# A change to a kernel

A Trainium2 kernel in raw Bass. Each change is traced through the code before it is run; then its result is given, and at the end why.

## The inputs

From the reference program:

~~~python
D_MODEL = 1024
BATCH = 1
SEQ = 512
DEPTH = 2
CHUNK = 64
D_MIX = D_MODEL
A_WIDTH = D_MIX // 4
A_HEADS = 4
A_HEAD_DIM = A_WIDTH // A_HEADS
A_BLOCK = 128
POOL_WINDOWS = (2, 4, 8, 16)
B_WIDTH = D_MIX // 4
B_GROUP_DIM = B_WIDTH // len(POOL_WINDOWS)
C_WIDTH = D_MIX - A_WIDTH - B_WIDTH
C_HEADS = 8
C_HEAD_DIM = C_WIDTH // C_HEADS
ROPE_BASE = 10000.0
IN_COLS = 2 * A_WIDTH + B_WIDTH + 4 * C_WIDTH
D_FF = ((8 * D_MODEL // 3 + 127) // 128) * 128
CONV_WIDTH = 3
EPS = 1e-6
DEPTH_2 = 1
D_RNN = D_MODEL // 2
RNN_BLOCKS = 8
RNN_BLOCK = D_RNN // RNN_BLOCKS
CONV_WIDTH_2 = 4
LRU_C = 8.0
N_HEADS = 8
HEAD_DIM = 64
N_KV = 2
REP = N_HEADS // N_KV
D_ATT = N_HEADS * HEAD_DIM
CMP_LEN = 32
CMP_STRIDE = 16
CMP_HIDDEN = 256
SLC_BLOCK = 64
SLC_TOPK = 16
WINDOW = 512
Q_BLOCK = 64
D_FF_2 = 4 * D_MODEL
NEG = -1e30
FORCED = 1e4
_drawn_inputs = setup_inputs
def setup_inputs(seed=0):
    out = dict(first_inputs(seed))
    for name, value in second_inputs(seed + 1).items():
        if name != "x":
            out[name + "_2"] = value
    return out
def setup_inputs(seed=0):
    import zlib
    import numpy as np
    out = dict(_drawn_inputs(seed))
    spreads = {}
    factors = {'a_vnorm_g': 5.748, 'lru_ba_2': 56.751, 'lru_bx_2': 25.725, 'cmp_pos_k_2': 8.0}
    for name, (base, spread) in spreads.items():
        noise = np.random.default_rng([zlib.crc32(name.encode()), seed]).standard_normal(out[name].shape)
        drawn = base * np.exp(spread * noise) if base else spread * noise
        out[name] = __import__('jax').numpy.asarray(drawn.astype(out[name].dtype))
    for name, factor in factors.items():
        out[name] = (out[name] * factor).astype(out[name].dtype)
    return out
~~~

## The kernel

This version passes the check below. Parts that the changes do not touch are left out, as marked.

~~~python
import numpy as np
import concourse.bass as bass
from concourse import mybir
from contextlib import ExitStack
F32 = mybir.dt.float32
F32R = mybir.dt.float32r
ALU = mybir.AluOpType
ACT = mybir.ActivationFunctionType
AX = mybir.AxisListType
P = 128
S = 512
D = 1024
KT = D // P
LAYERS = 2
NT = S // P
DFF = 2816
GRP = 2 * P
NG = DFF // GRP
# ... lines 19 to 24 left out
SLABW = 2048
RING = 3
ADA_SLABS = 24
# ... lines 28 to 33 left out
CMP0 = Q0 + 2
WO2 = CMP0 + 4
FF0 = WO2 + 4
SLABS = FF0 + 2 * NG2
# ... lines 38 to 46 left out
PC_RCONV = PC_POSTMLP + 8
# ... lines 48 to 53 left out
PC_N = PC_POS + 32
N_CMP = 31
CMPC = 34
KKW = 16 * CMPC + 16
# ... lines 58 to 66 left out
C1_KEEP = 2 * P
# ... lines 68 to 102 left out
    for first in range(2):
# ... lines 104 to 118 left out
def build(nc, weights, ada, params, xin, wsT, bsb_in, bw_in, cst1, cst2, gatew, w2k, w2v_in, lruw, yout):
    ctx = ExitStack()
    with ctx:
# ... lines 122 to 130 left out
        def sem(name):
            return ctx.enter_context(nc.semaphore(name))
        x = keep("x", [P, KT, S])
        xh = keep("xh", [P, KT, S], F32R)
        xl = keep("xl", [P, KT, S], F32R)
        wh = keep("wh", [P, RING, SLABW], F32R)
        raw_at = top[0]
        raw = keep("raw", [P, RING, SLABW])
        wl = at("wl", [P, RING, SLABW], F32R, raw_at)
        prm = keep("prm", [P, PC_N])
        keep1 = keep("keep1", [P, C1_KEEP])
        mod = keep("mod", [P, 48])
        silu_c = keep("silu_c", [P, KT])
        eps = keep("eps", [P, 1])
        std = keep("std", [P, S])
# ... lines 146 to 220 left out
        qc = keep("qc", [P, 2, S])
        gg = keep("gg", [P, 4, S])
        cx = keep("cx", [P, 4, S])
        big = top[0]
        rr = at("rr", [P, 4, S], F32, big)
        ii = at("ii", [P, 4, S], F32, big + 8192)
        mm = at("mm", [P, 4, S], F32, big + 16384)
        kkh = at("kkh", [P, 2, 2, KKW], F32R, big + 24576)
        kkl = at("kkl", [P, 2, 2, KKW], F32R, big + 24576 + size([P, 2, 2, KKW]))
# ... lines 230 to 234 left out
        adab_tail = at("adab_tail", [P, ADA_SLABS - LAYERS * NG, KT, GRP], F32, big)
# ... lines 236 to 241 left out
        ab2 = at("ab2", [P, 2, S], F32, ff_at + 28672)
        assert ff_at + 32768 <= big
        ps = ctx.enter_context(nc.psum_tensor("ps", [P, 8, S], F32))
        def bank(b):
# ... lines 246 to 255 stand in the diff
        silu_c_ready = sem("silu_c_ready")
        lru_exp = sem("lru_exp")
        lru_step = sem("lru_step")
        sq_ready, sq_used = sem("sq_ready"), sem("sq_used")
# ... lines 260 to 284 left out
        ada_loaded, ada_done, ada_evac = sem("ada_loaded"), sem("ada_done"), sem("ada_evac")
# ... lines 286 to 289 left out
        zeroed = sem("zeroed")
        gwh_ready, gw_split = sem("gwh_ready"), sem("gw_split")
        proj2_evac = sem("proj2_evac")
        dup_ready, kkh_ready, kk_split = sem("dup_ready"), sem("kkh_ready"), sem("kk_split")
        gate_ready, gates_sig, gates_ready = sem("gate_ready"), sem("gates_sig"), sem("gates_ready")
        hbias_ready, hid_ready = sem("hbias_ready"), sem("hid_ready")
# ... lines 296 to 299 left out
        decay_ready, aa_ready, uu_ready, scan_ready, rnn_ready = (sem("decay_ready"), sem("aa_ready"), sem("uu_ready"),
                                                              sem("scan_ready"), sem("rnn_ready"))
# ... lines 302 to 305 left out
        sq4_ready, sq4_used, std4_ready, rstd4_ready = sem("sq4_ready"), sem("sq4_used"), sem("std4_ready"), sem("rstd4_ready")
        nt4_ready, nh4_ready, nl4_ready = sem("nt4_ready"), sem("nh4_ready"), sem("nl4_ready")
# ... lines 308 to 316 left out
        vector_counts = (ada_evac, gv_ready, ada_summed, up_scaled, conv_done, ffn_added, sc_done, a_ready, act_split, y2_added, act2_split, ab_ready)
        def past(eng, s, n):
            eng.wait_ge(s, n + 1)
        def col(i, n=1):
            return prm[:, i:i + n] if isinstance(i, int) else prm[:, bass.ds(i, n)]
# ... lines 322 to 335 left out
        def _(sp):
            def load(n, s):
                sp.wait_ge(slab_used, n + 1)
                sp.dma_start(raw[:, s, :], cols_dram(n)).then_inc(raw_loaded[s], 16)
# ... lines 340 to 348 left out
            with sp.Fori(1, SLABS // RING) as i:
                for s in range(RING):
                    load(i * RING + s, s)
            for n in range(SLABS // RING * RING, SLABS):
# ... lines 353 to 356 left out
            sp.wait_ge(stored, 16 * KT)
        @block.gpsimd
        def _(pool):
            pool.memset(kpad[:, :, :, :], 0.0).then_inc(kpad_zero, 1)
# ... lines 361 to 367 stand in the diff
                low(n, n % RING)
        @block.tensor
        def _(pe):
            pe.sem_inc(slab_used, RING)
            for s in tensor_counts:
                pe.sem_inc(s, 1)
# ... lines 374 to 377 left out
            def slab_fm(n, s, b0, fresh=None, half=None, kts=tuple(range(KT)), start=True, stop=True):
# ... lines 379 to 382 left out
                for m, i in order:
# ... lines 384 to 387 left out
                    last = product(bank(b0 + m), wh[:, s, w], wl[:, s, w], xh[:, kt, :], xl[:, kt, :],
# ... lines 389 to 393 left out
            def slab_tm(n, s, b0):
                pe.wait_ge(slab_split, n + 1)
                for i in range(NT):
                    out = ps[:, b0 + i // 2, (i % 2) * GRP:(i % 2 + 1) * GRP]
                    tok = slice(i * P, (i + 1) * P)
                    for kt in range(KT):
                        w = slice(kt * GRP, (kt + 1) * GRP)
                        last = product(out, xh[:, kt, tok], xl[:, kt, tok], wh[:, s, w], wl[:, s, w], kt == 0, kt == KT - 1)
# ... lines 402 to 406 left out
            def sum_added(nk, th, buf):
                pe.wait_ge(sq_added, th * (KT - 2) + (KT - 2))
                pe.matmul(bank(7), ones, std[:, :], start=True, stop=False)
                pe.wait_ge(sq_ready, nk * KT + KT)
                pe.matmul(bank(7), ones, buf[:, 1, :], start=False, stop=True).then_inc(sum_done, 1)
            def ada_part(a):
                past(pe, ada_summed, a + 1)
                past(pe, ada_evac, a)
                for m in range(2):
# ... lines 416 to 422 stand in the diff
                    if c in fm_slabs:
                        pe.wait_ge(fm_evac, l * len(fm_slabs) + fm_slabs.index(c) + 1)
                    else:
                        pe.wait_ge(tm_evac, l * len(tm_slabs) + tm_slabs.index(c) + 1)
                for c in range(W_IN):
# ... lines 428 to 433 left out
                    if c == 0:
                        past(pe, ada_evac, l * NG)
# ... lines 436 to 441 left out
                    if c in (5, 7):
                        src, o = (q, 0) if c == 5 else (k, 4)
# ... lines 444 to 446 left out
                        for i in range(4):
                            if o:
                                pe.wait_ge(rope_part, l * 8 + i + 1)
                            pe.matmul(bank(4 + i), rot, src[:, i, :], start=True, stop=True).then_inc(rot_ready, 1)
# ... lines 451 to 529 left out
                def down(j, par, n, s):
# ... lines 531 to 533 left out
                    for o in range(KT):
                        if o >= 3:
                            past(pe, ffn_added, l * 8 * NG + j * 8 + o - 2)
                        for kt in range(2):
                            w = slice(kt * D + o * P, kt * D + o * P + P)
                            last = product(bank(4 + o % 3), wh[:, s, w], wl[:, s, w], ah[:, par, kt, :], al[:, par, kt, :],
# ... lines 540 to 542 left out
                ada_part(l * NG)
                with pe.Fori(0, (NG - 1) // 2) as it:
                    for v in range(2):
# ... lines 546 to 548 left out
                        down(it * 2 + v, v, n + 2, (MLP0 + 4) % RING)
                        ada_part(l * NG + j)
                down(NG - 1, 0, n0 + (LAYER_SLABS - 1), (LAYER_SLABS - 1) % RING)
            past(pe, ada_evac, LAYERS * NG)
# ... lines 553 to 560 stand in the diff
                if evacs[c]:
                    pe.wait_ge(proj2_evac, evacs[c])
                if c in (5, 6):
                    pe.wait_ge(cx_done, 2 * (c - 4))
                if c == 2:
# ... lines 566 to 577 stand in the diff
                    pe.wait_ge(cx_done, 4)
                    for i in range(4):
                        if c == 5:
                            pe.wait_ge(kk_split, i + 1)
# ... lines 582 to 587 stand in the diff
                for kt in range(KT):
                    last = product(ps[:, 4, i * 24:(i + 1) * 24], xh[:, kt, tok], xl[:, kt, tok], gwh[:, kt, :], gwl[:, kt, :],
                                   kt == 0, kt == KT - 1)
            last.then_inc(gate_ready, 1)
            pe.wait_ge(proj2_evac, 6)
            pe.wait_ge(sig_ready, 8)
            for kv in range(2):
                for part in range(2):
                    n = CMP0 + 2 * kv + part
                    s = n % RING
                    pe.wait_ge(slab_split, n + 1)
                    for a8 in range(8):
                        a = part * 8 + a8
                        mh = kkh[:, kv, :, 2 * a:2 * a + 16 * (CMPC - 1) + 1:16]
                        ml = kkl[:, kv, :, 2 * a:2 * a + 16 * (CMPC - 1) + 1:16]
                        for m in range(2):
                            w = slice(a8 * GRP + m * P, a8 * GRP + m * P + P)
# ... lines 605 to 611 stand in the diff
                            pe.matmul(bank(0), ones, rr[:, i, :], start=(i == 0), stop=(i == 3)).then_inc(sq4_used, 1)
            pe.wait_ge(gates_sig, 1)
            for m in range(2):
                for g in range(2):
                    last = pe.matmul(ps[:, 4, 0:N_CMP], w2kp[:, m, g, :], hid[:, 0, m, g, 0:N_CMP],
                                     start=(m == 0 and g == 0), stop=(m == 1 and g == 1))
            last.then_inc(kcv_ready, 1)
            pe.wait_ge(hid_ready, 8)
            for g in range(2):
# ... lines 621 to 625 left out
            pe.wait_ge(std4_ready, 1)
            def attend(r, first):
                def scores(U):
                    g, v = U // 9, U % 9
                    past(pe, sc_done, r * 18 + U - 2 if U >= 3 or not first else 0)
                    if v < 8:
                        i = v % 4
                        w = (i + 1) * P
                        pe.matmul(ps[:, U % 3, 0:w], qc[:, g, i * P:(i + 1) * P], ksw[:, v // 4, 0:w], start=True,
                                  stop=True).then_inc(s2_done, 1)
                    else:
                        for i in range(NT):
                            last = pe.matmul(ps[:, U % 3, i * 32:i * 32 + N_CMP], qc[:, g, i * P:(i + 1) * P], kcT[:, 0:N_CMP],
                                             start=True, stop=True)
                        last.then_inc(s2_done, 1)
                def turn(U):
                    v = U % 9
                    pe.wait_ge(p_ready, r * 18 + U + 1)
                    past(pe, pt_evac, r * 18 + U - 2 if U >= 3 or not first else 0)
# ... lines 645 to 652 left out
                if not first:
# ... lines 654 to 682 left out
            with pe.Fori(1, 4) as r:
# ... lines 684 to 689 left out
            for i in range(4):
                pe.wait_ge(sq4_ready, 4 + i + 1)
                pe.matmul(bank(7), ones, sqb2[:, i % 2, :], start=(i == 0), stop=(i == 3)).then_inc(sq4_used, 1)
# ... lines 693 to 704 left out
            def down2(g, par, n, s):
# ... lines 706 to 708 left out
                for o in range(KT):
                    if o >= 4:
                        past(pe, y2_added, g * 8 + o - 3)
                    for kt in range(2):
                        w = slice(kt * D + o * P, kt * D + o * P + P)
                        last = product(bank(2 + o % 4), wh[:, s, w], wl[:, s, w], ah2[:, par, kt, :], al2[:, par, kt, :],
# ... lines 715 to 717 left out
            with pe.Fori(0, (NG2 - 1) // 3) as it:
# ... lines 719 to 721 left out
                    down2(it * 3 + v, v, n + 1, (FF0 + 2 + 2 * v) % RING)
            down2(NG2 - 1, (NG2 - 1) % 3, SLABS - 1, (SLABS - 1) % RING)
            sum_added(8, 6, sqb2)
        @block.scalar
# ... lines 726 to 733 stand in the diff
            def used(n):
                act.wait_ge(slab_used, n + 1 + RING)
            def ahead(c, base, thirds):
                high(base + c + RING, (c + RING) % RING, thirds + (c + RING) // RING)
            def square(nk, i, buf, src, alone=None, th=None):
# ... lines 739 to 742 left out
                act.activation(buf[:, i % 2, :], src[:, i, :], ACT.Square).then_inc(sq_ready, 1)
            def root(alone=None, th=None):
# ... lines 745 to 748 left out
                act.activation(std[:, :], bank(7), ACT.Sqrt, bias=eps[:, :], scale=1.0 / D).then_inc(std_ready, 1)
            def highs(sk, buf, shift):
                for i in range(KT):
                    act.wait_ge(nt_ready, (sk - 2 * LAYERS) * KT + i + 1)
                    act.activation(xh[:, i, :], buf[:, i % 2, :], ACT.Identity, bias=mod[:, shift + i:shift + i + 1])\
# ... lines 754 to 760 stand in the diff
            act.wait_ge(eps_set, 1)
            high(0, 0, 0)
            for i in range(KT):
# ... lines 764 to 770 stand in the diff
                n0 = l * LAYER_SLABS
                n3 = l * (LAYER_SLABS // RING)
                for i in range(KT):
                    high_x(i, col(l * PC_LN + (PC_L + i)))
                high(n0 + 2, 2, n3)
                root(th=l * 2)
                for c in range(W_IN):
# ... lines 778 to 784 left out
                    if c == 1:
                        act.wait_ge(rt_done, l + 1)
                        act.activation(rtok[:, :], ps[:, 7, 0:NT], ACT.Copy).then_inc(rt_ready, 1)
                        act.wait_ge(rt_ready, l + 1)
                    if c in (1, 2, 7, 8):
                        for i in range(NT):
                            src = ps[:, b0 + i // 2, (i % 2) * GRP:(i % 2 + 1) * GRP]
                            dst = va[:, i, :] if c == 1 else xb[:, i, :] if c == 2 else vr[:, i, (c - 7) * GRP:(c - 6) * GRP]
                            last = act.activation(dst, src, ACT.Gelu_apprx_tanh if c == 1 else ACT.Copy, scale=rtok[:, i:i + 1])
# ... lines 794 to 798 left out
                    if c == 1:
                        act.wait_ge(tm_evac, l * 4 + 1)
                        for i in range(NT):
                            last = act.activation(ya[:, i // 2, (i % 2) * GRP:(i % 2 + 1) * GRP], va[:, i, :], ACT.Square, accum_out=vss[:, 0, i:i + 1])
                        last.then_inc(vss_ready, 1)
                        act.wait_ge(vss_ready, l + 1)
                        act.activation(vss[:, 1, :], vss[:, 0, :], ACT.Sqrt, bias=eps[:, :], scale=1.0 / GRP).then_inc(vstd_ready, 1)
                    ahead(c, n0, n3)
                act.wait_ge(tables_loaded, 16 * 3)
                act.activation(bw_cur[:, :, :].rearrange("p a b -> p (a b)"), cols(bw_f, l * 256, 256), ACT.Copy).then_inc(bw_ready, 1)
                for g in range(4):
                    act.wait_ge(pool_ready, l * 4 + g + 1)
                    h = slice(HD * (g % 2), HD * (g % 2) + HD)
                    act.activation(pooled[h, g // 2, :], ps[h, g, :], ACT.Copy).then_inc(pooled_ready, 1)
                for j in range(2):
                    act.wait_ge(ya_ready, l * 2 + j + 1)
                    act.activation(xh[:, j, :], ya[:, j, :], ACT.Copy).then_inc(mix_hi, 1)
                for j in range(2):
                    act.wait_ge(yb_ready, l * 2 + j + 1)
                    act.activation(xh[:, 2 + j, :], bank(4 + j), ACT.Copy, scale=col(l * PC_LN + (PC_L + 10 + j))).then_inc(mix_hi, 1)
                act.wait_ge(kpad_zero, 1)
                with act.Fori(0, 2) as it:
                    act.wait_ge(rope_done, l * 8 + 8)
                    for p in range(2):
# ... lines 823 to 826 left out
                        act.activation(vcur[:, p, :, :], vr[:, :, bass.ds(it * (2 * P) + p * P, P)], ACT.Copy).then_inc(staged, 1)
                    for p in range(2):
                        for hh in range(2):
                            h = slice(HD * hh, HD * hh + HD)
                            act.wait_ge(pv_done, l * 8 + it * 4 + (2 * p + hh + 4))
                            act.activation(y_f[h, bass.ds(it * (2 * S) + p * S, S)], ps[h, 6 + hh, :], ACT.Copy).then_inc(y_evac, 1)
                for t in range(2):
                    act.wait_ge(gr_ready, l * 4 + t + 1)
                    act.activation(ya[:, t, :], ya[:, t, :], ACT.Sqrt).then_inc(gsd_ready, 1)
                for t in range(2):
                    act.wait_ge(yc_ready, l * 4 + t + 3)
                    act.activation(gsq[:, t, :], y[:, 2 * t + 1, :], ACT.Square).then_inc(gsq_ready, 1)
                for turn, i in enumerate(turn_order):
                    if turn == 2:
                        for t in range(2):
                            act.wait_ge(gr_ready, l * 4 + t + 3)
                            act.activation(gsq[:, t, :], gsq[:, t, :], ACT.Sqrt).then_inc(gsd_ready, 1)
                    act.wait_ge(gm_ready, l * 4 + turn + 1)
                    act.activation(xh[:, 4 + i, :], y[:, i, :], ACT.Copy).then_inc(mix_hi, 1)
# ... lines 846 to 864 left out
                def conv_tap(r, j):
                    c = l * PC_CONVN + j * 16 + (PC_CONV + r * 4)
                    past(act, up_scaled, l * 4 * NG + j * 4 + r + 1)
                    act.activation(cv[:, r, :], upb[:, r, :], ACT.Identity, bias=col(c + 3), scale=col(c + 2)).then_inc(cv_init, 1)
                def mlp_step(j, base, thirds, c, par):
# ... lines 870 to 880 left out
                    for r in range(2):
                        past(act, a_ready, l * 2 * NG + j * 2 + r + 1)
                        act.activation(ah[:, par, r, :], ab[:, r, :], ACT.Copy).then_inc(ah_ready, 1)
                mlp_step(0, n0, n3, MLP0, 0)
                with act.Fori(0, (NG - 1) // 2) as it:
# ... lines 886 to 896 left out
            for dst, src in ((t2[:, :], cst2), (gw[:, :, :], gatew), (w2kp[:, :, :, :], w2k), (w2v[:, :, :], w2v_in),
                             (lru[:, :, :, :], lruw)):
                act.dma_start(dst, src).then_inc(tables2_loaded, 16)
            for t in range(ADA_SLABS - LAYERS * NG):
                act.dma_start(adab_tail[:, t, :, :].rearrange("p k c -> p (k c)"), ada[LAYERS * NG + t, :, :]).then_inc(ada_loaded, 16)
# ... lines 902 to 905 left out
            act.wait_ge(tables2_loaded, 16 * 5)
            act.activation(gwh[:, :, :], gw[:, :, :], ACT.Copy).then_inc(gwh_ready, 1)
            highs(4, nt2, shift=0)
            high(B2 + 2, (B2 + 2) % RING, (B2 + 2) // RING)
# ... lines 910 to 916 stand in the diff
                b0 = 2 * (c % 2)
                for m in range(2):
                    if c == 0:
                        last = act.activation(kcv[:, m, :], bank(b0 + m), ACT.Copy)
                    elif c == 1:
                        last = act.activation(ksw[:, m, :], bank(b0 + m), ACT.Copy)
                    elif c == 2:
                        last = act.activation(vv[:, 2 * m:2 * m + 2, :], ps[:, b0 + m, :].rearrange("p (i d) -> p i d", i=2), ACT.Copy)
                    elif c in (3, 4):
                        i = 2 * (c - 3) + m
                        act.activation(cx[:, i, :], bank(b0 + m), ACT.Identity, bias=col(PC_RCONV + 5 * i + 4),
                                       scale=col(PC_RCONV + 5 * i + 3)).then_inc(cx_init, 1)
                    elif c in (5, 6):
                        last = act.activation(gg[:, 2 * (c - 5) + m, :], bank(b0 + m), ACT.Gelu_apprx_tanh)
                    else:
                        last = act.activation(q2[:, 2 * (c - 7) + m, :], bank(b0 + m), ACT.Copy, scale=-HD ** -0.5)
# ... lines 933 to 938 stand in the diff
                            act.activation(kkh[0:HD, kv, g, 0:S], ps[0:HD, 4 + 2 * kv + g, :], ACT.Copy)
                            act.activation(kkh[HD:P, kv, g, 0:S - 1], ps[HD:P, 4 + 2 * kv + g, 1:S], ACT.Copy)
                            act.activation(kkh[:, kv, g, S:S + 31:2], col(PC_POS + 16 * kv, 16), ACT.Copy).then_inc(kkh_ready, 1)
                if c in (5, 6):
                    for i in range(4):
                        act.wait_ge(lru_ready, 4 * (c - 5) + i + 1)
                        act.activation((rr, ii)[c - 5][:, i, :], bank(4 + i), ACT.Sigmoid, bias=col((PC_BA, PC_BX)[c - 5] + i))\
                           .then_inc(sig_ready, 1)
                if c == 6:
                    act.wait_ge(sig_ready, 8)
                    act.wait_ge(lru_step, 15)
                    for i in range(4):
                        act.activation(mm[:, i, :], rr[:, i, :], ACT.Tanh, scale=lru_c[:, 5, i:i + 1]).then_inc(th_ready, 1)
                    act.wait_ge(th_ready, 4)
                    for i in range(4):
                        act.activation(rr[:, i, :], rr[:, i, :], ACT.Exp, scale=lru_c[:, 4, i:i + 1]).then_inc(decay_ready, 1)
                    for i in range(4):
                        act.activation(mm[:, i, :], mm[:, i, :], ACT.Sqrt, scale=-1.0).then_inc(sqrt_ready, 1)
# ... lines 957 to 976 stand in the diff
                act.wait_ge(hbias_ready, 2 * kv + 2)
                for m in range(2):
                    for g in range(2):
                        act.activation(hid[:, kv, m, g, 0:N_CMP], ps[:, 2 + 4 * kv + m, g * CMPC:g * CMPC + N_CMP],
                                       ACT.Gelu_apprx_tanh, bias=hbias[:, 2 * kv + m:2 * kv + m + 1]).then_inc(hid_ready, 1)
            act.wait_ge(kcv_ready, 1)
            act.activation(kcT[:, 0:N_CMP], ps[:, 4, 0:N_CMP], ACT.Copy).then_inc(kcv_evac, 1)
# ... lines 984 to 990 stand in the diff
                    act.activation(qc[h, g, :], cols(q2_f[h, :], r * S, S), ACT.Copy)
                    act.activation(tsl[:, g, :], alibi, ACT.Copy, scale=cols(slopes, r + 4 * g, 1)).then_inc(staged2, 1)
                def exps(U):
                    past(act, sc_done, r * 18 + U + 1)
                    if U % 9 < 8:
                        w = (U % 9 % 4 + 1) * P
                        act.activation(pb[:, U % 3, 0:w], pb[:, U % 3, 0:w], ACT.Exp, bias=soft[:, 0, U:U + 1], scale=-1.0,
                                       accum_out=soft[:, 1, U:U + 1]).then_inc(exp_done, 1)
                    else:
                        act.activation(pb[:, U % 3, 0:P], pb[:, U % 3, 0:P], ACT.Exp, scale=-1.0).then_inc(exp_done, 1)
                def keep_turned(U):
# ... lines 1002 to 1004 left out
                    if v < 8:
                        i = v % 4
                        act.activation(pt[:, v // 4, 0:i + 1, i * P:(i + 1) * P],
                                       ps[:, 3 + U % 3, 0:(i + 1) * P].rearrange("p (j t) -> p j t", t=P), ACT.Copy)\
                           .then_inc(pt_evac, 1)
                    else:
                        act.activation(ptc[0:N_CMP, :], ps[0:N_CMP, 3 + U % 3, :], ACT.Copy).then_inc(pt_evac, 1)
                past(act, s2_done, r * 18)
                past(act, sc_done, r * 18)
                stage(0)
                for U in range(18):
# ... lines 1016 to 1021 stand in the diff
                        head_out(r - 1, 1)
                    if U == 14:
                        head_out(r, 0)
                keep_turned(16)
                keep_turned(17)
            def head_out(r, g):
                h = slice(HD * g, HD * g + HD)
                act.wait_ge(values_used, r * 6 + 3 * g + 6)
                act.activation(cols(att_f[h, :], r * S, S), ps[h, 6 + g, :], ACT.Copy).then_inc(att_evac, 1)
            attend(0, True)
            with act.Fori(1, 4) as r:
# ... lines 1033 to 1035 left out
            for i in range(4):
                if i >= 2:
                    act.wait_ge(sq4_used, 4 + i - 1)
                act.activation(sqb2[:, i % 2, :], att[:, i, :], ACT.Square).then_inc(sq4_ready, 1)
            act.wait_ge(sq4_used, 8)
            act.wait_ge(rstd4_ready, 1)
            act.activation(std[:, :], bank(7), ACT.Sqrt, bias=eps[:, :], scale=2.0 / D).then_inc(std4_ready, 1)
            for i in range(4):
                act.wait_ge(nt4_ready, 4 + i + 1)
                act.activation(xh[:, 4 + i, :], nt2[:, i % 2, :], ACT.Copy).then_inc(nh4_ready, 1)
            for w in range(4):
                n = WO2 + w
                used(n)
                for m in range(2):
                    act.activation(ymix[:, 2 * w + m, :], bank(2 * (w % 2) + m), ACT.Copy).then_inc(y_ready, 1)
# ... lines 1051 to 1053 left out
                if w < 3:
                    after(n)
# ... lines 1056 to 1061 left out
            after(FF0 - 1)
            def relu_step(g, n, thirds, n_s, par):
# ... lines 1064 to 1068 left out
                for r in range(2):
                    past(act, rl_ready, g * 2 + r + 1)
                    act.activation(ah2[:, par, r, :], rl[:, r, :], ACT.Square).then_inc(ah2_ready, 1)
                if n_s is not None:
                    high(n + RING, n_s, thirds)
            relu_step(0, FF0, (FF0 + RING) // RING, FF0 % RING, 0)
            with act.Fori(0, (NG2 - 1) // 3 - 1) as it:
                for v in range(3):
# ... lines 1077 to 1080 left out
                    high(n + 1 + RING, (c + 1) % RING, it * 2 + (c + 1 + RING) // RING)
            for g in range(NG2 - 3, NG2):
                n = FF0 - 1 + 2 * g
                relu_step(g, n, (n + RING) // RING, n % RING if n + RING < SLABS else None, g % 3)
                used(n + 1)
                after(n + 1)
            for i in range(KT):
                past(act, y2_added, 8 * NG2 - 8 + i + 1)
                square(8, i, sqb2, ymix, th=6)
            root(th=6)
        @block.vector
        def _(dve):
# ... lines 1093 to 1099 stand in the diff
            def lru_op(ins):
                step[0] += 1
                ins.then_inc(lru_step, 1)
                dve.wait_ge(lru_step, step[0])
# ... lines 1104 to 1116 left out
            def add_square(nk, th, i, buf):
                dve.wait_ge(sq_ready, nk * KT + i + 1)
                if i == 1:
                    ins = dve.tensor_tensor(std[:, :], buf[:, 0, :], buf[:, 1, :], ALU.add)
                else:
                    dve.wait_ge(sq_added, th * (KT - 2) + i - 1)
                    ins = dve.tensor_tensor(std[:, :], std[:, :], buf[:, i % 2, :], ALU.add)
                ins.then_inc(sq_added, 1)
            def inverse(nk):
                dve.wait_ge(std_ready, nk + 1)
                dve.reciprocal(rstd[:, :], std[:, :]).then_inc(rstd_ready, 1)
                dve.wait_ge(rstd_ready, nk + 1)
            def low_x(sk, gain):
                for i in range(KT):
                    dve.wait_ge(nh_ready, sk * KT + i + 1)
                    dve.scalar_tensor_tensor(xl[:, i, :], x[:, i, :], gain(i), xh[:, i, :].bitcast(F32), ALU.mult, ALU.subtract)\
                       .then_inc(nl_ready, 1)
            def normalise(nk, sk, buf, gain, shift):
                inverse(nk)
                def low(i):
                    dve.wait_ge(nh_ready, sk * KT + i + 1)
                    dve.scalar_tensor_tensor(xl[:, i, :], buf[:, i % 2, :], mod[:, shift + i:shift + i + 1],
                                             xh[:, i, :].bitcast(F32), ALU.add, ALU.subtract).then_inc(nl_ready, 1)
                for i in range(KT):
# ... lines 1141 to 1143 left out
                    if i >= 1:
                        low(i - 1)
# ... lines 1146 to 1157 left out
            def ada_out(a):
                past(dve, ada_done, a + 1)
                dve.tensor_tensor(cols(mod, a * 2, 2), ps[:, 7, 0:2], col(a * 2 + PC_ADAB, 2), ALU.add).then_inc(ada_evac, 1)
# ... lines 1161 to 1164 left out
            with dve.Fori(0, LAYERS) as l:
# ... lines 1166 to 1199 left out
                for j in range(2):
                    for hh in range(2):
# ... lines 1202 to 1204 left out
                        dve.scalar_tensor_tensor(o, ps[h, 4:8, j * 256 + hh * P:j * 256 + hh * P + P],
                                                 prm[h, bass.ds(l * PC_LN + (PC_L + 8 + j), 1)], b, ALU.mult, ALU.add).then_inc(ya_part, 1)
# ... lines 1207 to 1210 left out
                for j in range(2):
                    dve.wait_ge(mix_hi, l * 8 + j + 1)
                    dve.tensor_tensor(xl[:, j, :], ya[:, j, :], xh[:, j, :].bitcast(F32), ALU.subtract).then_inc(mix_split, 1)
                for j in range(2):
                    dve.wait_ge(mix_hi, l * 8 + j + 3)
                    dve.scalar_tensor_tensor(xl[:, 2 + j, :], bank(4 + j), col(l * PC_LN + (PC_L + 10 + j)),
                                             xh[:, 2 + j, :].bitcast(F32), ALU.mult, ALU.subtract).then_inc(mix_split, 1)
# ... lines 1218 to 1244 left out
                for half in range(2):
# ... lines 1246 to 1259 left out
                    for turn, i, dev in turns:
                        dve.wait_ge(mix_hi, l * 8 + turn + 5)
                        dve.tensor_tensor(xl[:, 4 + i, :], y[:, i, :], xh[:, 4 + i, :].bitcast(F32), ALU.subtract).then_inc(mix_split, 1)
# ... lines 1263 to 1321 left out
                with dve.Fori(0, (NG - 1) // 2) as it:
# ... lines 1323 to 1348 left out
            for i in range(KT):
                dve.scalar_tensor_tensor(x[:, i, :], x[:, i, :], col(PC_FINAL + i), rstd[:, :], ALU.mult, ALU.mult).then_inc(xf_ready, 1)
            past(dve, ada_evac, LAYERS * NG)
            def fold(n, scale, g):
# ... lines 1353 to 1367 stand in the diff
            dve.wait_ge(zeroed, 1)
            for kv in range(2):
                for g in range(2):
                    dve.wait_ge(kkh_ready, 2 * kv + g + 1)
                    b = 4 + 2 * kv + g
                    dve.tensor_tensor(kkl[0:HD, kv, g, 0:S], ps[0:HD, b, :], kkh[0:HD, kv, g, 0:S].bitcast(F32), ALU.subtract)
                    dve.tensor_tensor(kkl[HD:P, kv, g, 0:S - 1], ps[HD:P, b, 1:S], kkh[HD:P, kv, g, 0:S - 1].bitcast(F32), ALU.subtract)
                    dve.tensor_tensor(kkl[:, kv, g, S:S + 31:2], col(PC_POS + 16 * kv, 16), kkh[:, kv, g, S:S + 31:2].bitcast(F32),
                                      ALU.subtract).then_inc(kk_split, 1)
            for c in range(2):
                for tap in (1, 2, 3):
                    for m in range(2):
# ... lines 1380 to 1384 left out
                        dve.scalar_tensor_tensor(cx[:, i, tap:S], ps[:, 2 * ((c + 1) % 2) + m, 0:S - tap],
                                                 col(PC_RCONV + 5 * i + 3 - tap), cx[:, i, tap:S],
# ... lines 1387 to 1389 left out
            for i in range(4):
                dve.tensor_tensor(ii[:, i, :], ii[:, i, :], cx[:, i, :], ALU.mult).then_inc(ix_ready, 1)
            for i in range(4):
                dve.wait_ge(decay_ready, i + 1)
                dve.wait_ge(sqrt_ready, i + 1)
                dve.scalar_tensor_tensor(mm[:, i, :], rr[:, i, :], 1.0, mm[:, i, :], ALU.add, ALU.mult).then_inc(aa_ready, 1)
            for i in range(4):
                dve.wait_ge(aa_ready, i + 1)
                dve.wait_ge(ix_ready, i + 1)
                dve.tensor_tensor(mm[:, i, :], mm[:, i, :], ii[:, i, :], ALU.mult).then_inc(uu_ready, 1)
            for i in range(4):
                dve.wait_ge(uu_ready, i + 1)
                dve.tensor_tensor_scan(cx[:, i, :], rr[:, i, :], mm[:, i, :], 0.0, ALU.mult, ALU.add).then_inc(scan_ready, 1)
            dve.wait_ge(proj2_evac, 5)
            for i in range(4):
                dve.wait_ge(scan_ready, i + 1)
                dve.tensor_tensor(cx[:, i, :], cx[:, i, :], gg[:, i, :], ALU.mult).then_inc(rnn_ready, 1)
            dve.wait_ge(gates_sig, 1)
            dve.tensor_scalar(gates[:, 0, 0:8], gates[:, 0, 0:8], seen, None, ALU.mult).then_inc(gates_ready, 1)
            def branch_norm(b, src, g, buf):
                dve.wait_ge(std4_ready, b + 1)
                dve.reciprocal(rstd[:, :], std[:, :]).then_inc(rstd4_ready, 1)
                dve.wait_ge(rstd4_ready, b + 1)
                def low4(i):
                    dve.wait_ge(nh4_ready, 4 * b + i + 1)
                    dve.tensor_tensor(xl[:, 4 * b + i, :], buf(i), xh[:, 4 * b + i, :].bitcast(F32), ALU.subtract).then_inc(nl4_ready, 1)
                for i in range(4):
                    if 4 * b + i >= 2:
                        dve.wait_ge(nl4_ready, 4 * b + i - 1)
                    dve.scalar_tensor_tensor(buf(i), src[:, i, :], col(g + i), rstd[:, :], ALU.mult, ALU.mult).then_inc(nt4_ready, 1)
# ... lines 1420 to 1422 left out
            dve.wait_ge(rnn_ready, 4)
# ... lines 1424 to 1486 left out
            def post_norm(nk, n, first):
                inverse(nk)
                for i in range(KT + 1):
# ... lines 1490 to 1492 left out
                    if i >= 1:
                        dve.wait_ge(pn_ready, first + i)
# ... lines 1495 to 1525 left out
                    def activation(o):
                        if o in (1, 2):
                            relu_square(it * 3 + (1 + v), o - 1)
                        if o in (3, 4):
                            relu_low(it * 3 + (1 + v), (1 + v) % 3, o - 3)
# ... lines 1531 to 1542 left out
def kernel(**inputs):
# ... lines 1544 to 1576 left out
        for part in range(2):
# ... lines 1578 to 1589 left out
    prm = []
# ... lines 1591 to 1602 left out
    prm = np.ascontiguousarray(np.concatenate(prm, 1))
# ... lines 1604 to 1640 left out
~~~

## The check

Each version is built for the chip and then run in the instruction-level simulator with its race detector on. The run must end, and the outputs must be finite and agree with the reference within bounds. A version can fail by a data race, a semaphore race, a deadlock, NaN or inf, wrong values, a read of memory that it has not written, or a refusal by the build. The simulator fills memory that was never written with NaN and refuses most reads of bytes that still belong to an earlier tile.

## Change 1, to the kernel above

~~~diff
--- before.py
+++ after.py
@@ -246,10 +246,11 @@
             return ps[:, b, :]
         raw_loaded = [sem(f"raw_loaded{s}") for s in range(RING)]
         hi_made = sem("hi_made")
+        hi_copied = sem("hi_copied")
         slab_split = sem("slab_split")
         slab_used = sem("slab_used")
         x_loaded = [sem(f"x_loaded{i}") for i in range(2)]
-        params_loaded = sem("params_loaded")
+        params_loaded, keep1_loaded = sem("params_loaded"), sem("keep1_loaded")
         ws_loaded = sem("ws_loaded")
         tables_loaded = sem("tables_loaded")
         eps_set = sem("eps_set")
@@ -361,7 +362,14 @@
             def low(n, s):
                 pool.wait_ge(hi_made, n + 1)
                 pool.tensor_tensor(wl[:, s, :], raw[:, s, :], wh[:, s, :].bitcast(F32), ALU.subtract).then_inc(slab_split, 1)
-            with pool.Fori(0, SLABS // RING) as i:
+            low(0, 0)
+            pool.wait_ge(raw_loaded[1], 16)
+            pool.tensor_copy(wh[:, 1, :], raw[:, 1, :]).then_inc(hi_copied, 1)
+            pool.wait_ge(hi_copied, 1)
+            pool.sem_inc(hi_made, 1)
+            low(1, 1)
+            low(2, 2)
+            with pool.Fori(1, SLABS // RING) as i:
                 for s in range(RING):
                     low(i * RING + s, s)
             for n in range(SLABS // RING * RING, SLABS):
@@ -416,7 +424,7 @@
                     last = pe.matmul(ps[:, 7, m:m + 1], ada_acc[:, m * P:(m + 1) * P], ones[:, 0:1], start=True, stop=True)
                 last.then_inc(ada_done, 1)
             fm_slabs, tm_slabs = (0, 3, 4, 5, 6, 9, 10), (1, 2, 7, 8)
-            pe.wait_ge(params_loaded, 16 * 2)
+            pe.wait_ge(keep1_loaded, 16)
             with pe.Fori(0, LAYERS) as l:
                 n0 = l * LAYER_SLABS
                 def evacuated(c):
@@ -553,8 +561,6 @@
             sum_added(4, 4, sqb)
             sum_squares(5, 0, sqb2)
             pe.wait_ge(tables2_loaded, 16 * 5)
-            pe.wait_ge(gw_split, 1)
-            pe.wait_ge(zeroed, 1)
             evacs = (None, None, 1, 2, 3, None, None, 4, 5)
             for c in range(CMP0 - B2):
                 n = B2 + c
@@ -566,12 +572,13 @@
                     slab_tm(n, n % RING, 2 * (c % 2))
                 else:
                     slab_fm(n, n % RING, 2 * (c % 2), fresh=(nl_ready, 4 * KT) if c == 0 else None)
-                if c < 2:
-                    ada_part(LAYERS * NG + c)
+                if c in (1, 2):
+                    ada_part(LAYERS * NG + c - 1)
                 if c == 2:
-                    past(pe, ada_evac, ADA_SLABS)
                     for kv in range(2):
                         for g in range(2):
+                            if kv == 1 and g == 1:
+                                past(pe, ada_evac, ADA_SLABS)
                             pe.matmul(bank(4 + 2 * kv + g), dup[:, g * P:(g + 1) * P], kcv[:, kv, :], start=True,
                                       stop=True).then_inc(dup_ready, 1)
                 if c in (5, 6):
@@ -582,6 +589,8 @@
                         else:
                             pe.wait_ge(sig_ready, i + 1)
                         pe.matmul(bank(4 + i), lru[:, c - 5, i, :], cx[:, i, :], start=True, stop=True).then_inc(lru_ready, 1)
+            pe.wait_ge(gw_split, 1)
+            pe.wait_ge(zeroed, 1)
             pe.wait_ge(sig_ready, 5)
             for i in range(NT):
                 tok = slice(i * P, (i + 1) * P)
@@ -605,7 +614,7 @@
                             out = ps[:, 2 + 4 * kv + m, 0:2 * CMPC].rearrange("p (g c) -> p g c", g=2)
                             last = product(out, wh[:, s, w], wl[:, s, w], mh, ml, a == 0, a == 15)
                     last.then_inc(slab_used, 1)
-                    if kv == 1 and part == 0:
+                    if kv == 0 and part == 0:
                         pe.wait_ge(proj2_evac, 7)
                         for i in range(4):
                             pe.wait_ge(sq4_ready, i + 1)
@@ -726,8 +735,8 @@
         def _(act):
             for s in scalar_counts:
                 act.sem_inc(s, 1)
-            for dst, src in ((prm[:, :], params), (keep1[:, :], cst1[:, 0:C1_KEEP])):
-                act.dma_start(dst, src).then_inc(params_loaded, 16)
+            act.dma_start(prm[:, :], params).then_inc(params_loaded, 16)
+            act.dma_start(keep1[:, :], cst1[:, 0:C1_KEEP]).then_inc(keep1_loaded, 16)
             def high(n, s, third):
                 act.wait_ge(raw_loaded[s], third * 16 + 16)
                 act.activation(wh[:, s, :], raw[:, s, :], ACT.Copy).then_inc(hi_made, 1)
@@ -754,7 +763,7 @@
                        .then_inc(nh_ready, 1)
             def high_x(i, gain):
                 act.activation(xh[:, i, :], x[:, i, :], ACT.Copy, scale=gain).then_inc(nh_ready, 1)
-            act.wait_ge(params_loaded, 16 * 2)
+            act.wait_ge(params_loaded, 16)
             act.activation(silu_c[:, :], col(PC_C, KT), ACT.Silu).then_inc(silu_c_ready, 1)
             act.wait_ge(lru_step, 1)
             act.activation(lru_c[:, 1, :], lru_c[:, 0, :], ACT.Exp, scale=-1.0).then_inc(lru_exp, 1)
@@ -764,7 +773,6 @@
                 if i % (KT // 2) == 0:
                     act.wait_ge(x_loaded[i // (KT // 2)], 16)
                 square(0, i, sqb, x, th=0)
-            high(1, 1, 0)
             for dst, src in ((t1[:, :], cst1[:, C1_KEEP:C1_N]), (bsb[:, :, :], bsb_in), (bw[:, :, :], bw_in)):
                 act.dma_start(dst, src).then_inc(tables_loaded, 16)
             with act.Fori(0, LAYERS) as l:
@@ -910,7 +918,6 @@
             def after(n):
                 if n + RING < SLABS:
                     high(n + RING, n % RING, (n + RING) // RING)
-            act.wait_ge(zeroed, 1)
             for c in range(CMP0 - B2):
                 n = B2 + c
                 used(n)
@@ -933,6 +940,7 @@
                 if c not in (3, 4):
                     last.then_inc(proj2_evac, 1)
                 if c == 2:
+                    act.wait_ge(zeroed, 1)
                     for kv in range(2):
                         for g in range(2):
                             act.wait_ge(dup_ready, 2 * kv + g + 1)
@@ -957,20 +965,20 @@
                 after(n)
             act.wait_ge(gate_ready, 1)
             act.activation(gates[:, :, :].rearrange("p i c -> p (i c)"), ps[:, 4, 0:NT * 24], ACT.Sigmoid).then_inc(gates_sig, 1)
+            for i in range(4):
+                act.wait_ge(rnn_ready, i + 1)
+                act.activation(rr[:, i, :], cx[:, i, :], ACT.Square).then_inc(sq4_ready, 1)
+            act.wait_ge(sq4_used, 4)
+            act.activation(std[:, :], bank(0), ACT.Sqrt, bias=eps[:, :], scale=2.0 / D).then_inc(std4_ready, 1)
             for kv in range(2):
                 for part in range(2):
+                    if part == 0 and kv == 1:
+                        for i in range(4):
+                            act.wait_ge(nt4_ready, i + 1)
+                            act.activation(xh[:, i, :], mm[:, i, :], ACT.Copy).then_inc(nh4_ready, 1)
                     used(CMP0 + 2 * kv + part)
                     if kv + part < 2:
                         after(CMP0 + 2 * kv + part)
-                    if part == 0 and kv == 1:
-                        for i in range(4):
-                            act.wait_ge(rnn_ready, i + 1)
-                            act.activation(rr[:, i, :], cx[:, i, :], ACT.Square).then_inc(sq4_ready, 1)
-                        act.wait_ge(sq4_used, 4)
-                        act.activation(std[:, :], bank(0), ACT.Sqrt, bias=eps[:, :], scale=2.0 / D).then_inc(std4_ready, 1)
-                        for i in range(4):
-                            act.wait_ge(nt4_ready, i + 1)
-                            act.activation(xh[:, i, :], mm[:, i, :], ACT.Copy).then_inc(nh4_ready, 1)
                 for m in range(2):
                     act.activation(hbias[:, 2 * kv + m:2 * kv + m + 1], ps[:, 2 + 4 * kv + m, POS_COL:POS_COL + 1], ACT.Copy)\
                        .then_inc(hbias_ready, 1)
@@ -984,7 +992,6 @@
             act.wait_ge(kcv_ready, 2)
             act.activation(vcs[0:N_CMP, :], ps[0:N_CMP, 5, 0:P], ACT.Copy).then_inc(kcv_evac, 1)
             act.wait_ge(nl4_ready, 4)
-            after(CMP0 + 3)
             def attend(r, first):
                 def stage(g):
                     h = slice(HD * g, HD * g + HD)
@@ -1016,6 +1023,8 @@
                     exps(U)
                     if U == 0:
                         stage(1)
+                    if U == 3 and first:
+                        after(CMP0 + 3)
                     if U >= 2:
                         keep_turned(U - 2)
                     if U == 5 and not first:
@@ -1093,7 +1102,7 @@
             for s in vector_counts:
                 dve.sem_inc(s, 1)
             dve.memset(eps[:, :], EPS).then_inc(eps_set, 1)
-            dve.wait_ge(params_loaded, 16 * 2)
+            dve.wait_ge(params_loaded, 16)
             dve.wait_ge(silu_c_ready, 1)
             lam = col(PC_LAM, 4)
             step = [0]
@@ -1353,15 +1362,16 @@
                 dve.scalar_tensor_tensor(gains[:, n, :], mod[:, scale:scale + KT], 1.0, col(g, KT), ALU.add, ALU.mult).then_inc(gains_ready, 1)
             for n, (scale, g) in enumerate(((8, PC_PREMIX), (16, PC_POSTMIX), (32, PC_PREMLP))):
                 fold(n, scale, g)
-            dve.memset(kkh[:, :, :, :].bitcast(F32), 0.0)
-            dve.memset(kkl[:, :, :, :].bitcast(F32), 0.0)
-            dve.memset(qc[:, :, :], 0.0).then_inc(zeroed, 1)
             dve.wait_ge(gains_ready, 3)
             normalise(5, 4, nt2, lambda i: gains[:, 0, i:i + 1], shift=0)
             dve.wait_ge(gwh_ready, 1)
             dve.tensor_tensor(gwl[:, :, :], gw[:, :, :], gwh[:, :, :].bitcast(F32), ALU.subtract).then_inc(gw_split, 1)
             for t in range(ADA_SLABS - LAYERS * NG):
                 ada_sum(LAYERS * NG + t, adab_tail[:, t, :, :], ADA_SLABS)
+                if t == 0:
+                    dve.memset(kkh[:, :, :, :].bitcast(F32), 0.0)
+                    dve.memset(kkl[:, :, :, :].bitcast(F32), 0.0)
+                    dve.memset(qc[:, :, :], 0.0).then_inc(zeroed, 1)
                 ada_out(LAYERS * NG + t)
             past(dve, ada_evac, ADA_SLABS)
             fold(3, 40, PC_POSTMLP)
~~~

### Trace

1. Hunks in order.
 - New semaphores `hi_copied` and `keep1_loaded`.
 - Pool: the first three slabs are peeled, and Pool copies `raw[:,1]` to `wh[:,1]` and adds one to `hi_made`.
 - PE waits `keep1_loaded` 16 before the layers.
 - PE: the `gw_split`/`zeroed` waits move behind the projection loop. `ada_part` 22 and 23 go to c=1 and c=2. The `ada_evac` wait moves to just before the bank 7 dup.
 - PE: the `rr` square sum into bank 0 goes from kv=1 to kv=0, part 0.
 - ACT: the load semaphore is split, and `high(1,1,0)` is removed. `zeroed` is waited at c=2.
 - ACT: the four `rr` squares and the `std` root move in front of the kv loop. The `xh` copies move before `used(CMP0+2)`, and `after(CMP0+3)` moves into `attend` at U=3.
 - DVE: it waits only for `prm`, and the `kkh`/`kkl`/`qc` memsets move behind the first tail `ada_sum`.

2. Slab 1. Can `low(1,1)` read `wh[:,1]` before it is written? Pool runs `low(0,0)` (hi_made>=1), waits `raw_loaded[1]` 16, copies, waits `hi_copied` 1, then does `sem_inc(hi_made,1)`. At `low(1,1)` the copy has completed.

3. ACT's `high(2)` may add to `hi_made` before Pool does. `low(0)` needs 1, and only `high(0)` can be first on ACT. `low(1)` needs 2, and Pool is already behind `high(0)` and its own increment, so an early `high(2)` gives it nothing false. `low(2)` needs 3, that is high(0), Pool's and high(2). `low(3)` needs 4, with the same logic. Two engines do increment one semaphore without mutual order, but no wait is met falsely. A strict detector is a small residual risk.

4. Slot 1 reuse. `load(4,1)` waits slab_used>=5, and `high(4)` waits `used(1)`, the same count. PE uses slab 1 after slab_split>=2, which Pool gives after the copy. That orders Pool's write of `wh[:,1]` before ACT's. The copy has one SBUF input and an F32R SBUF output, an output dtype Pool already writes in `wl`.

5. Parameter loads. `silu_c` and `lam` come from `prm`, covered by params_loaded 16. `ones` is read by PE, which waits `keep1_loaded` if it lies in `keep1`. The definitions of those views are left out.

6. Tail ada. PE at c=1 runs `ada_part(22)`, needing summed 23. DVE reaches `ada_sum(22)` after normalise and `gwh_ready`, both independent of ACT's c loop. DVE then zeroes, and `ada_out(22)` waits `ada_done`. At c=2, `ada_part(23)` needs summed 24, and then dups go to banks 4, 5, 6. `past(ada_evac, 24)` stands before bank 7, where DVE reads `ps[:,7,0:2]`. No cycle, and bank 7 is guarded.

7. `zeroed`. ACT's first `kkh` write is at c=2 behind `wait_ge(zeroed,1)`, and DVE's `kkl` writes stand behind its own wait. `adab_tail` covers big..big+16384 and `kkh` starts at big+24576, so the memset does not hit the second tail slab. ACT at c=0 follows a PE slab that needs `nl_ready` from DVE's normalise, so earlier DVE work is still ordered. The gate matmuls reading `gwl` have `gw_split` in front.

8. Moved norm, forward progress. ACT waits `gate_ready`, then `rnn_ready` 1..4, squares, then `sq4_used` 4. PE reaches its sum after slab CMP0, whose high part came from `after(CMP0-3)`. It waits proj2_evac 7 (c=0,1,2,5,6,7,8), so bank 0 is evacuated. The compression outputs lie in banks 2, 3 and 6, 7. `nt4_ready` comes from DVE after `std4_ready` 1. No deadlock here.

9. `xh` copies. `gate_ready` is on the last gate product, the last PE reader of `xh` in this phase, and ACT waited for it. This closes.

10. Which orderings did the old position of `sq4_ready` carry? Old ACT order: kv=0 parts, `hbias`, four `hid[:,0,m,g]` activations (`hid_ready` 1..4), then at kv=1, part 0 the squares incrementing `sq4_ready`. PE at kv=1, part 0 waited `sq4_ready` 1..4. ACT is strict FIFO per the Trainium skill's ScalarE/queue notes, so that wait put PE behind the kv=0 `hid` writes.

11. New ACT order: squares, `sq4_used`, root, kv=0 parts, `hbias`, and only then the four `hid[:,0]` writes. PE's `sq4_ready` waits now say nothing about `hid`. After the kv loop PE executes `pe.wait_ge(gates_sig, 1)` and then `pe.matmul(ps[:, 4, 0:N_CMP], w2kp[:, m, g, :], hid[:, 0, m, g, 0:N_CMP], ...)`. `pe.wait_ge(hid_ready, 8)` comes only after that group. `gates_sig` is incremented before the squares, so it does not cover `hid` either.

12. Does a slab wait supply the edge instead? The last slab PE consumes is CMP0+3. Its `high` is made by `after(CMP0)`, at kv=0, part 0, before the `hid` writes of kv=0. `slab_split` CMP0+4 therefore follows from an ACT instruction earlier than `hid`. Slab CMP0+4 (WO2) is made by `after(CMP0+1)`, also before `hid`, and PE does not wait for it here. Kv=1 writes banks 6 and 7 with no printed wait on ACT. No edge from ACT's `hid[:,0]` writes to PE's read remains.

13. In time, PE runs two more slabs of products before that read, so the values would probably be right in one run. The two accesses are still unordered.

14. `after(CMP0+3)` at U=3 makes slab WO2+2, which the output projection needs only after attention. ACT's `used(CMP0+3)` stood earlier in the kv loop. It closes.

15. Ranking: the SBUF race on `hid[:,0]` is present on every schedule, since ordering is absent. The shared `hi_made` is sound by count and only a slight risk. Forecast: the race detector reports ACT's write of `hid` against PE's read for `kcT`.

Verdict before the run: it fails with a data race (chance of passing: 7 in 100).

### Result

The version failed with a data race.

~~~text
RaceCondition: Single-core race (core 0)
READ(hid_101) without proper synchronization with prior op WRITE(hid_101) which is Activation instruction #609, but this READ is only synchronized with Activation instructions through #605.
Prior Instruction I-5335 : ACT Activation wait:S[hbias_ready]>=2 out=[dt.float32@hid_101_set:[[256, 128], [1, 31]]] in=[dt.float32@ps_set+1024:[[4096, 128], [1, 31]], dt.float32@hbias_102_set:[[4, 128], [1, 1]], 1, 0] func=ActivationFunctionType.Gelu_apprx_tanh  update:S[hid_ready]++1
Current Instruction I-3058 :  PE Matmult wait:S[gates_sig]>=1 out=[dt.float32@ps_set+2048:[[4096, 128], [1, 31]]] in=[dt.float32@hid_101_set:[[256, 128], [1, 31]], dt.float32@w2kp_98_set:[[512, 128], [1, 128]]] start_tensor_calc=True stop_tensor_calc=False tile_size=(128, 128) tile_position=(0, 0) 
~~~

## Trying a fix

Steps 10 to 12 found it: `hid_101` is `hid`, the PE Matmult waiting `gates_sig` is the `w2kp` product, and Activation #609, waiting `hbias_ready` 2, is its first kv=0 writer. The bound #605 fits the CMP0+3 `high`. Four `hid_ready` counts cover kv=0.

~~~diff
--- before.py
+++ after.py
@@ -621,4 +621,5 @@
                             pe.matmul(bank(0), ones, rr[:, i, :], start=(i == 0), stop=(i == 3)).then_inc(sq4_used, 1)
             pe.wait_ge(gates_sig, 1)
+            pe.wait_ge(hid_ready, 4)
             for m in range(2):
                 for g in range(2):
~~~

The first four `hid_ready` increments come from the kv=0 activations, in ACT order, so count 4 puts PE behind every `hid[:, 0]` write. Those activations need only compression products that PE has already issued, so no cycle arises. The later four increments follow on the same engine. The remaining risk is a fault the first one hid, such as the `hi_made` increments shared by Pool and ACT; the run went past those without a report. Chance of passing: 87 in 100.

The patched version passed the check.

The run confirms that the wait removes the reported race and that nothing hidden fails in the check; the patched version was not run on a chip. It cures the fault, and the whole change stays. Because the count 4 stands before the first product, it also holds the first three products until the last of the four `hid` writes; the counts 1 to 4, one before each product, would order the same accesses. The forecast's "need only compression products" is false: ACT's `after(CMP0+1)` stands before those activations and waits for `raw_loaded`. That load waits for slabs up to CMP0+1, which PE has used before the new wait, so there is still no cycle. The shared `hi_made` increments were not tested alone.

## Why change 1 failed

The deciding rule comes from the code and the message: a cross-engine read needs a wait that is met only after the write. Before the change, the squares at kv=1, part 0 gave that edge as a side effect. The Trainium skill's overview calls unsynchronised access to the same memory by independent engines a real hazard, so a chip could read stale `hid`. ACT first waits on a slab load there. How often PE would win is not run.

The trace in hindsight. Steps 10 to 12 decided it, and they hold. The counts 7 for `proj2_evac`, 5 for slot 1 and 16384 bytes for `adab_tail` also hold. Step 5 rested on left-out definitions, and the remark on likely values in step 13 was a guess. The patched version keeps the two incrementers of `hi_made`, the Pool copy, the moved memsets and the late `after(CMP0+3)`, so those doubts are settled for the checker only.

To carry over. When an instruction that raises a semaphore is moved earlier on its engine, list the reads and writes that it used to follow and now precedes. For each access on another engine that conflicts with one of them, check that some wait still orders the two.
